# A change to a kernel

A Trainium2 kernel in raw Bass. Each change is traced through the code before it is run; then its result is given, and at the end why.

## The inputs

From the reference program:

~~~python
D_MODEL = 1024
BATCH = 1
SEQ = 256
DEPTH = 2
GRID_W = 64
CTX_LEN = 256
N_MIXERS = 2
N_HYENA = (DEPTH + N_MIXERS - 1) // N_MIXERS
N_MLSTM = DEPTH // N_MIXERS
N_SUB = 3
N_MOD = 3 * N_SUB
D_FF = 2816
NORM_EPS = 1e-6
POS_BASE = 10000.0
HY_ORDER = 2
HY_SHORT = 3
HY_EMB = 33
HY_BANDS = (HY_EMB - 1) // 2
HY_FILT_HIDDEN = 64
HY_DECAY_SLOW = -math.log(1e-2) / 1.5
HY_DECAY_FAST = -math.log(1e-2) / 0.3
ML_INNER = 2 * D_MODEL
ML_HEADS = 4
ML_HEAD_DIM = ML_INNER // ML_HEADS
ML_QKV_BLOCK = 4
ML_CONV = 3
ML_CHUNK = 64
ML_NORM_EPS = 1e-5
ML_FGATE_BIAS_LO = 3.0
ML_FGATE_BIAS_HI = 6.0
kernel_name = 'hyena_mlstm_macaron_dit'
~~~

The reference program's inputs, by name, type and shape:

~~~text
x: float32 [1, 256, 1024]
c: float32 [1, 1024]
ctx: float32 [1, 256, 1024]
c_ctx: float32 [1024]
ada_w: float32 [2, 1024, 9216]
ada_b: float32 [2, 9216]
norm_g: float32 [2, 3, 1024]
final_g: float32 [1024]
ffn_w_in: float32 [2, 2, 1024, 5632]
ffn_w_out: float32 [2, 2, 2816, 1024]
hy_w_in: float32 [1, 1024, 3072]
hy_b_in: float32 [1, 3072]
hy_conv_w: float32 [1, 3, 3072]
hy_conv_b: float32 [1, 3072]
hy_f_w1: float32 [1, 33, 64]
hy_f_b1: float32 [1, 64]
hy_f_w2: float32 [1, 64, 64]
hy_f_b2: float32 [1, 64]
hy_f_w3: float32 [1, 64, 4096]
hy_f_b3: float32 [1, 4096]
hy_f_freq: float32 [1, 2, 64]
hy_log_decay: float32 [1, 2, 2, 1024]
hy_skip: float32 [1, 2, 1024]
hy_w_out: float32 [1, 1024, 1024]
hy_b_out: float32 [1, 1024]
ml_w_up: float32 [1, 1024, 4096]
ml_conv_w: float32 [1, 3, 2048]
ml_conv_b: float32 [1, 2048]
ml_w_q: float32 [1, 512, 4, 4]
ml_w_k: float32 [1, 512, 4, 4]
ml_w_v: float32 [1, 512, 4, 4]
ml_w_gate: float32 [1, 6144, 16]
ml_b_gate: float32 [1, 16]
ml_norm_g: float32 [1, 2048]
ml_skip: float32 [1, 2048]
ml_w_down: float32 [1, 2048, 1024]
~~~

## The kernel

This version passes the check below. Parts that the changes do not touch are left out, as marked.

~~~python
import math
from contextlib import ExitStack
import numpy as np
import concourse.bass as bass
from concourse import mybir
F32 = mybir.dt.float32
F32R = mybir.dt.float32r
ALU = mybir.AluOpType
ACT = mybir.ActivationFunctionType
P = 128
D = 1024
KT = D // P
CTX = 256
LAT = 256
TOK = CTX + LAT
# ... lines 16 to 21 left out
INNER = 2 * D
HEADS = 4
DH = INNER // HEADS
HT = DH // P
IT = INNER // P
# ... lines 27 to 33 left out
ALLC, LATC = slice(0, TOK), slice(CTX, TOK)
SEQS = ((slice(0, CTX), 0), (slice(CTX, TOK), 1))
G_FFN = [0, 49, 82, 139]
G_HYIN, G_HYOUT, G_MLUP, G_MLDN = 33, 45, 115, 131
N_BLOCKS = 172
def column_places():
    at, n = {}, 0
    for name, k in (("norm_g", 48), ("final_g", 8), ("hy_b_in", 24), ("hy_conv_w", 72), ("hy_conv_b", 24),
# ... lines 42 to 48 stand in the diff
def build(nc, dram):
    at, n_vec = column_places()
    with ExitStack() as ctx:
        place = [-(-nc.sbuf_base // 64) * 64]
        def fixed(name, shape, dt=F32):
            n = int(np.prod(shape[1:])) * 4
            t = nc.alloc_sbuf_tensor_at(name, shape, dt, offset=place[0])
            place[0] += -(-n // 32) * 32
            return t
        def over(name, shape, offset, dt=F32):
            return nc.alloc_sbuf_tensor_at(name, shape, dt, offset=offset)
        def sem(name):
            return ctx.enter_context(nc.semaphore(name))
# ... lines 62 to 72 left out
        scr_at = place[0]
        scratch = fixed("scratch", [P, 24, TOK])
        tmp_at = place[0]
# ... lines 76 to 78 left out
        vec = fixed("vec", [P, n_vec])
        mods = fixed("mods", [P, 144, 2])
        mod_cols = mods[:].rearrange("p a b -> p (a b)")
        coef_a = fixed("coef_a", [P, NSUB, KT, 2])
        coef_g = fixed("coef_g", [P, NSUB, KT, 2])
        ident = fixed("ident", [P, P])
# ... lines 85 to 91 stand in the diff
            return vec[:, at[name] + i:at[name] + i + n]
        hidden = scratch
        silu_g = over("silu_g", [P, 2, TOK], tmp_at)
        ada_part = over("ada_part", [P, 512], tmp_at + 4096)
        cond_bc = over("cond_bc", [P, 2, D], ada_at)
        ada_w = over("ada_w", [P, 2, D], ada_at + 8192)
        ada_prod = over("ada_prod", [P, D], scr_at + FT * TOK * 4)
        nrm = scr_at + 32768
# ... lines 100 to 118 left out
        pad = over("pad", [P, 2, 2, 258], tmp_at)
# ... lines 120 to 123 left out
        pwa = over("pwa", [P, 2, 512], tmp_at)
        gb = over("gb", [P, KT, 2], tmp_at + 6144)
        gate_t = over("gate_t", [P, 4, 256], tmp_at)
        pwb = over("pwb", [P, 2, 512], tmp_at + 4096)
        wg4 = over("wg4", [P, 3, IT, 4, 16], kst_at)
        w4 = over("w4", [P, 3, IT, 4], kst_at + 24576)
# ... lines 130 to 136 stand in the diff
        zs = over("zs", [P, IT, LAT], scr_at + 32768)
        row_i = over("row_i", [P, 2, TOK], tmp_at)
        row_f = over("row_f", [P, 2, TOK], tmp_at + 4096)
        row_c = over("row_c", [P, 2, TOK], ada_at)
        row_d = over("row_d", [P, 2, TOK], ada_at + 4096)
        row_e = over("row_e", [P, 2, TOK], ada_at + 8192)
        row_g = over("row_g", [P, 2, TOK], ada_at + 12288)
# ... lines 144 to 149 stand in the diff
        pc = over("pc", [P, TOK], act_at + 20480)
        acols = over("acols", [P, 256], act_at + 22528)
        ym = over("ym", [P, IT, LAT], scr_at)
        out_sb = over("out_sb", [P, KT, LAT], scr_at)
        ps = ctx.enter_context(nc.psum_tensor("ps", [P, 8, 512], F32))
        s_const, s_tok, s_pos = sem("const_loaded"), sem("tokens_loaded"), sem("pos_loaded")
        s_mlp, s_fdft = sem("mlp_loaded"), sem("filter_dft_loaded")
        s_w3 = [sem(f"w3_loaded{u}") for u in range(4)]
        s_decay = [sem(f"decay_loaded{u}") for u in range(4)]
        s_dft, s_bdt, s_mask, s_out = sem("dft_loaded"), sem("gate_w_loaded"), sem("mask_loaded"), sem("out_stored")
        w_loaded = [sem("w_loaded0"), sem("w_loaded1")]
        w_hi_done, w_lo_done, w_used = sem("w_hi_done"), sem("w_lo_done"), sem("w_used")
        ada_loaded = [sem(f"ada_loaded{s}") for s in range(5)]
        ada_used, ada_evac, ada_cols, ada_mods = sem("ada_used"), sem("ada_evac"), sem("ada_cols"), sem("ada_mods")
        cond_zero, cond_ready = sem("cond_zero"), sem("cond_ready")
        cond_loaded, cond_rows = sem("cond_rows_loaded"), sem("cond_rows_ready")
        adaw_loaded = [sem("adaw_loaded0"), sem("adaw_loaded1")]
        adaw_used, scales_ready, gates_ready = sem("adaw_used"), sem("scales_ready"), sem("gates_ready")
        h_ready, sq_ready, ss_done, std_ready = sem("h_ready"), sem("sq_ready"), sem("ss_done"), sem("std_ready")
        rstd_ready, diag_ready, rb_ready = sem("rstd_ready"), sem("diag_ready"), sem("rb_ready")
        tn_ready, uhi_ready, u_ready = sem("tn_ready"), sem("uhi_ready"), sem("u_ready")
        sq_added, in_free = sem("sq_added"), sem("in_free")
        coef_a_ready, coef_g_ready = sem("coef_a_ready"), sem("coef_g_ready")
        silu_done, mul_done = sem("silu_done"), sem("mul_done")
        in_hi, in_lo, y_done = sem("in_hi"), sem("in_lo"), sem("y_done")
        f_pe, f_act, f_dve = sem("filter_pe"), sem("filter_act"), sem("filter_dve")
        pad_zero, pad_ready, conv_step = sem("pad_zero"), sem("pad_ready"), sem("conv_step")
        t_done, t_evac, fwd_done, fwd_evac = sem("t_done"), sem("t_evac"), sem("fwd_done"), sem("fwd_evac")
        pw_done, inv_done, z_done, hy_step = sem("pw_done"), sem("inv_done"), sem("z_done"), sem("hy_step")
        comb_step = sem("comb_step")
# ... lines 180 to 187 stand in the diff
            sem("rcol_done"), sem("rcol_ready"), sem("bc_done"), sem("a_dve"), sem("a_exp"))
        pt_done, pt_evac, pv_done, pv_evac, stat_done = (
            sem("pt_done"), sem("pt_evac"), sem("pv_done"), sem("pv_evac"), sem("stat_done"))
        hn_norm = sem("hn_norm")
        hn_std, hn_ready, hnt_done, ym_step, ym_ready = (
            sem("hn_std"), sem("hn_ready"), sem("hnt_done"), sem("ym_step"), sem("ym_ready"))
        out_ready = sem("out_ready")
# ... lines 195 to 202 left out
        ROW = {s: i + 1 for i, s in enumerate(
            ("zero", "gsum0", "gsum1", "i0", "f0", "i1", "f1", "abs", "lf", "cum0", "cum1", "cum2", "cum3", "g",
             "max0", "max1", "max2", "max3", "m"))}
        PE_F = {s: i + 1 for i, s in enumerate(
            ["mlp0", "mlp1", "taps0_0", "taps0_1", "taps1_0", "taps1_1",
             "re0_0", "re0_1", "im0_0", "im0_1", "sums0", "taps2_0", "taps2_1",
             "re1_0", "re1_1", "im1_0", "im1_1", "sums1", "taps3_0", "taps3_1",
# ... lines 210 to 225 stand in the diff
        @block.sync
        def _(sp):
            def load_w(g, i=0):
                if g >= 2:
                    sp.wait_ge(w_lo_done, g - 1 + 2 * i)
                src = dram["w_stream"][g] if isinstance(i, int) else \
                    dram["w_stream"][bass.ds(g + 2 * i, 1)].rearrange("a p n -> (a p) n")
                sp.dma_start(w_raw[:, g % 2, :], src).then_inc(w_loaded[g % 2], 16)
# ... lines 234 to 237 left out
            sp.dma_start(fsmall[:], dram["fsmall"]).then_inc(s_mlp, 16)
            sp.dma_start(vec[:], dram["vec"]).then_inc(s_mlp, 16)
            def filter_unit(u):
                if u >= 2:
                    sp.wait_ge(f_pe, PE_F[f"taps{u - 2}_1"])
                    sp.wait_ge(f_act, ACT_F[f"window{u - 2}"])
                sp.dma_start(w3aug[0:FILT + 1, u % 2], dram["w3aug"][u]).then_inc(s_w3[u], 16)
                sp.dma_start(edecay[:, u % 2].rearrange("p d c -> p (d c)"),
                             dram["log_decay"][u].to_broadcast([P, 1024])).then_inc(s_decay[u], 16)
            filter_unit(0)
            sp.dma_start(dft_f[:], dram["dft_f"]).then_inc(s_fdft, 16)
            sp.dma_start(ones[:], dram["ones"]).then_inc(s_const, 16)
            sp.dma_start(ident[:], dram["ident"]).then_inc(s_const, 16)
# ... lines 251 to 260 stand in the diff
            sp.dma_start(dft_h[:], dram["dft_f"]).then_inc(s_dft, 16)
            sp.dma_start(dft_i[:], dram["dft_i"]).then_inc(s_dft, 16)
            load_w(47)
            load_w(48)
            sp.wait_ge(pw_done, 8)
            for kind in range(3):
                sp.dma_start(wg4[:, kind], dram["wg4"][kind]).then_inc(s_bdt, 16)
            sp.dma_start(w4[:], dram["w4"]).then_inc(s_bdt, 16)
            load_pairs(49, 33)
            sp.wait_ge(adaw_used, 2 * ADA_TILES)
            sp.dma_start(bd[:, 0], dram["bd"][0]).then_inc(bd_loaded[0], 16)
# ... lines 272 to 282 stand in the diff
            sp.wait_ge(w_used, G_MLDN)
            sp.dma_start(mask[:], dram["mask"]).then_inc(s_mask, 16)
            load_pairs(133, 19)
            load_w(171)
            for k in (0, KT // 2):
                sp.wait_ge(out_ready, k + KT // 2)
                sp.dma_start(dram["out"][:, k:k + KT // 2], out_sb[:, k:k + KT // 2]).then_inc(s_out, 16)
# ... lines 290 to 295 stand in the diff
                pool.dma_start(ada_in[j % 5], dram["ada_stream"][j]).then_inc(ada_loaded[j % 5], 16)
            pool.wait_ge(ada_used, 2 * ADA_PAIRS)
            pool.dma_start(cond_bc[:].rearrange("p c k -> p (c k)"),
                           dram["cond_rows"].to_broadcast([P, 2 * D])).then_inc(cond_loaded, 16)
# ... lines 300 to 309 left out
            for it in range(8):
                hd, jt = it // 2, it % 2
                pool.wait_ge(sc_evac, hd + 1)
                pool.tensor_tensor(score_b[:, hd, jt], score[:, hd, jt, LATC], mask[:, 1, jt], ALU.mult).then_inc(masked, 1)
# ... lines 314 to 317 left out
        def _(act):
            def split_w(g, i=0):
                if g >= N_BLOCKS:
                    return
                act.wait_ge(w_loaded[g % 2], 16 * (g // 2 + 1) + 16 * i)
                if g >= 2:
                    act.wait_ge(w_used, g - 1 + 2 * i)
                act.activation(w_hi[:, g % 2, :], w_raw[:, g % 2, :], ACT.Copy).then_inc(w_hi_done, 1)
# ... lines 326 to 333 left out
            def root(n, cols):
                w = (cols.stop - cols.start) // P
                act.wait_ge(ss_done, n + 1)
                act.activation(cols4[:, 0, 0:w], ps[:, 0, 0:w], ACT.Sqrt, bias=col("eps_norm")).then_inc(std_ready, 1)
# ... lines 338 to 349 left out
            def ffn_in(f, cols, first_out):
                g0 = G_FFN[f]
                def step(p, i=0):
# ... lines 353 to 355 left out
                    act.activation(silu_g[:, :, cols], ps[:, 0:2, cols], ACT.Silu).then_inc(silu_done, 1)
# ... lines 357 to 364 left out
            def out_proj(o, cols, src, first_ready):
                g0, nb = OUT_BLOCKS[o], OUT_N[o]
                def split_in(b, i=0):
# ... lines 368 to 376 left out
                    act.activation(act_hi[:, s:s + 2, cols], src(b, i), ACT.Copy).then_inc(in_hi, 1)
# ... lines 378 to 390 left out
                    for b in range(2 * loops, nb - 1):
                        step(b)
                return first, rest
            act.wait_ge(s_mlp, 32)
# ... lines 395 to 401 stand in the diff
                act.wait_ge(s_decay[u], 16)
                e = edecay[:, u % 2]
                act.activation(e, e, ACT.Exp).then_inc(f_act, 1)
                act.wait_ge(f_act, ACT_F[f"decay{u}"])
                if u > 0:
                    act.wait_ge(f_dve, DVE_F[f"taps{u - 1}"])
# ... lines 408 to 411 left out
            def tap_squares(u):
                act.wait_ge(f_dve, DVE_F[f"taps{u}"])
                if u > 0:
                    act.wait_ge(f_pe, PE_F[f"sums{u - 1}"])
                act.activation(fsq[:], fk[:], ACT.Square).then_inc(f_act, 1)
            def token_squares(b):
                act.wait_ge(h_ready, 2 * b + 2)
                if b == 3:
                    act.wait_ge(f_dve, DVE_F["hadd0"])
                act.activation(hsq[:, (0, 1, 2, 1)[b]], h[:, 2 * b:2 * b + 2, :], ACT.Square).then_inc(f_act, 1)
            def spectrum_out(u, part):
                for m in range(2):
# ... lines 424 to 449 stand in the diff
            def ffn(f, n, cols):
                first, rest = out_proj(n, cols, hidden_tiles(cols), lambda e, b: e.wait_ge(in_free, 2 * f + b + 1))
                ffn_in(f, cols, first)
                rest()
                squares(n + 1, cols)
            affine(0, ALLC)
            split_w(1)
            spectrum_out(3, 1)
            act.wait_ge(f_pe, PE_F["sums3"])
            act.activation(rnorm[:].rearrange("p o c -> p (o c)"), ps[:, 5, 16:32], ACT.Sqrt,
                           bias=col("eps_filt")).then_inc(f_act, 1)
            act.wait_ge(cond_loaded, 16)
            act.activation(cond_bc[:], cond_bc[:], ACT.Silu).then_inc(cond_rows, 1)
# ... lines 463 to 465 left out
            def hy_in(j, i=0):
                for t in range(2):
                    tile = 2 * j + t
                    if tile == 0:
                        act.wait_ge(pad_zero, 1)
# ... lines 471 to 474 left out
                    act.activation(pad[:, t, :, 1:257],
                                   ps[:, 2 * (j % 2) + t, :].rearrange("p (s n) -> p s n", s=2), ACT.Identity,
                                   bias=vec[:, bass.ds(at["hy_b_in"] + tile + 4 * i, 1)]).then_inc(pad_ready, 1)
# ... lines 478 to 483 left out
            for st in range(8):
# ... lines 485 to 487 left out
                act.activation(zt[:, st % 2], ps[:, 6:8, :], ACT.Copy).then_inc(t_evac, 1)
# ... lines 489 to 491 left out
                act.activation(zf[:, (st + 1) % 2], ps[:, 0:4, :], ACT.Copy).then_inc(fwd_evac, 1)
# ... lines 493 to 502 left out
            ffn(2, 3, ALLC)
            affine(4, ALLC)
            split_w(G_MLUP + 1)
            for j in range(8):
                for t in range(2):
                    tile = 2 * j + t
                    if tile == 0:
                        act.wait_ge(pad_zero, 2)
# ... lines 511 to 534 stand in the diff
            act.wait_ge(xs_done, IT)
            def z_step(j, i=0, split=True):
                act.wait_ge(w_used, G_MLUP + 9 + j + 2 * i)
                act.activation(zs[:, bass.ds(2 * j + 4 * i, 2), :], ps[:, 2 * (j % 2):2 * (j % 2) + 2, LATC],
                               ACT.Silu).then_inc(z_evac, 1)
                if split:
                    split_w(G_MLUP + 10 + j, i)
# ... lines 542 to 544 left out
            act.activation(row_c[R], row_c[R], ACT.Exp, scale=-1.0).then_inc(row_act, 1)
            act.wait_ge(row_act, 1)
            act.activation(row_c[R], row_c[R], ACT.Ln, bias=col("one")[R]).then_inc(row_act, 1)
# ... lines 548 to 550 left out
            act.activation(row_c[R], row_d[R], ACT.Exp, scale=-1.0).then_inc(row_act, 1)
# ... lines 552 to 558 left out
            act.activation(acols[:, 16:32], ps[:, 6, 16:32], ACT.Copy).then_inc(rcol_ready, 1)
            act.wait_ge(rcol_ready, 1)
            def weights(it):
                hd, jt = it // 2, it % 2
                act.wait_ge(bc_done, hd + 1)
# ... lines 564 to 569 left out
            def values(it):
                act.wait_ge(pv_done, it + 1)
                act.activation(ht[it % 2][:, it // 2 * DH:(it // 2 + 1) * DH], ps[:, 7 - 7 * (it % 2), :],
                               ACT.Copy).then_inc(pv_evac, 1)
            def deviation(g):
                act.wait_ge(stat_done, 8 * (g + 1))
                act.activation(acols[:, 152 + 4 * g:156 + 4 * g],
                               acols[:, 64 + 8 * g:72 + 8 * g].rearrange("p (a b) -> p a b", b=2)[:, :, 1],
                               ACT.Sqrt, bias=col("eps_ml")).then_inc(hn_std, 1)
# ... lines 579 to 586 left out
            for it in range(8):
# ... lines 588 to 594 left out
                act.activation(pt[:, it % 2], ps[:, 6 - 5 * (it % 2), :].rearrange("p (a c) -> p a c", a=4),
                               ACT.Copy).then_inc(pt_evac, 1)
# ... lines 597 to 614 left out
        def _(dve):
            def split_w(g, i=0):
                if g >= N_BLOCKS:
                    return
                dve.wait_ge(w_hi_done, g + 1 + 2 * i)
                dve.tensor_tensor(w_lo[:, g % 2, :], w_raw[:, g % 2, :], w_hi[:, g % 2, :].bitcast(F32),
                                  ALU.subtract).then_inc(w_lo_done, 1)
# ... lines 622 to 626 left out
            def ada_bias(q):
                dve.wait_ge(ada_cols, q + 1)
                b = vec[:, bass.ds(at["ada_b"] + 4 * q, 4)].rearrange("p (a b) -> p a b", b=1)
                dve.tensor_tensor(mods[:, bass.ds(4 * q, 4), :], ps[:, 5, 0:8].rearrange("p (a b) -> p a b", b=2),
                                  b.to_broadcast([P, 4, 2]), ALU.add).then_inc(ada_mods, 1)
# ... lines 632 to 792 left out
            dve.memset(fmlp[FILT:FILT + 1, 3, :], 1.0).then_inc(f_dve, 1)
            dve.wait_ge(s_mlp, 32)
# ... lines 795 to 801 left out
            for stage in range(2):
                n = DVE_F[f"arg{stage}_0"] - 1
                dve.wait_ge(f_pe, PE_F[f"mlp{stage}"])
                bias = col("f_b1" if stage == 0 else "f_b2")[0:FILT]
                dve.tensor_scalar(X, ps[0:FILT, 2, 0:256], bias, col("f_freq", stage)[0:FILT],
                                  ALU.add, ALU.mult).then_inc(f_dve, 1)
                dve.wait_ge(f_dve, n + 1)
                dve.tensor_scalar(N, X, 1.0 / two_pi, magic, ALU.mult, ALU.add).then_inc(f_dve, 1)
                dve.wait_ge(f_dve, n + 2)
                dve.tensor_scalar(N, N, magic, None, ALU.subtract).then_inc(f_dve, 1)
                dve.wait_ge(f_dve, n + 3)
                dve.scalar_tensor_tensor(X, N, -c1, X, ALU.mult, ALU.add).then_inc(f_dve, 1)
                dve.wait_ge(f_dve, n + 4)
                dve.scalar_tensor_tensor(X, N, -c2, X, ALU.mult, ALU.add).then_inc(f_dve, 1)
                dve.wait_ge(f_dve, n + 5)
                dve.scalar_tensor_tensor(X, N, -c3, X, ALU.mult, ALU.add).then_inc(f_dve, 1)
                dve.wait_ge(f_dve, n + 6)
                dve.tensor_scalar(X, X, pi32, -pi32, ALU.min, ALU.max).then_inc(f_dve, 1)
            def taps(u):
                dve.wait_ge(f_act, ACT_F[f"window{u}"])
                if u > 0:
                    dve.wait_ge(f_act, ACT_F[f"squares{u - 1}"])
                for t in range(2):
                    dve.wait_ge(f_pe, PE_F[f"taps{u}_{t}"])
                    dve.tensor_tensor(fk[:, 0, t], ps[:, 2 * t, :], window[:, 0, t], ALU.mult)
                    last = dve.scalar_tensor_tensor(fk[:, 1, t], ps[:, 2 * t + 1, :], col("tap_mask", t),
                                                    window[:, 1, t], ALU.mult, ALU.mult)
                last.then_inc(f_dve, 1)
            def sum_diff(u):
                dve.wait_ge(f_dve, DVE_F[f"taps{u}"])
                if u > 0:
                    dve.wait_ge(f_pe, PE_F[f"im{u - 1}_1"])
                dve.tensor_tensor(fsd[:, 0], fk[:, 0], fk[:, 1], ALU.add).then_inc(f_dve, 1)
                dve.tensor_tensor(fsd[:, 1], fk[:, 0], fk[:, 1], ALU.subtract).then_inc(f_dve, 1)
            def add_taps(u):
                dve.wait_ge(f_act, ACT_F[f"squares{u}"])
                dve.tensor_tensor(fsq[:, 0], fsq[:, 0], fsq[:, 1], ALU.add).then_inc(f_dve, 1)
                dve.wait_ge(f_dve, DVE_F[f"half{u}"])
                dve.tensor_tensor(fsq[:, 0, 0], fsq[:, 0, 0], fsq[:, 0, 1], ALU.add).then_inc(f_dve, 1)
            def add_token_squares(b):
                dve.wait_ge(f_act, ACT_F[f"hsq{b}"])
                if b > 1:
                    dve.wait_ge(f_dve, DVE_F[f"hadd{b - 2}"])
                dve.tensor_tensor(hsq[:, 0], hsq[:, 0], hsq[:, (0, 1, 2, 1)[b]], ALU.add).then_inc(f_dve, 1)
# ... lines 846 to 848 left out
            ada_bias(0)
            add_taps(0)
            taps(1)
            dve.wait_ge(s_tok, 16)
            dve.wait_ge(s_pos, 16)
            for m in range(KT):
# ... lines 855 to 876 stand in the diff
            add_taps(3)
            scaled(0, ALLC)
            split_w(1)
            dve.wait_ge(f_act, ACT_F["std"])
            dve.reciprocal(rnorm[:], rnorm[:]).then_inc(f_dve, 1)
            ffn(0, 0, ALLC, c0=0, n_ada=NFI)
            norm(1, ALLC)
            split_w(G_HYIN + 1)
            dve.memset(pad[:], 0.0).then_inc(pad_zero, 1)
            def conv(dst, t, w0, wn, b0, tile, i, per, step_sem):
# ... lines 887 to 889 left out
                dve.tensor_scalar(dst, pad[:, t, :, 1:257], c(w0 + wn), c(b0), ALU.mult, ALU.add).then_inc(step_sem, 1)
                dve.wait_ge(step_sem, n + 1)
                dve.scalar_tensor_tensor(dst, pad[:, t, :, 0:256], c(w0), dst, ALU.mult, ALU.add).then_inc(step_sem, 1)
# ... lines 893 to 982 left out
            for kind in range(3):
                ins = dve.tensor_tensor(wg4[:, kind, :, 0], wg4[:, kind, :, 0], wg4[:, kind, :, 1], ALU.add)
            ins.then_inc(comb_step, 1)
            dve.wait_ge(comb_step, 3)
            dve.tensor_tensor(w_comb[:, :, 0], wg4[:, 0, :, 0], wg4[:, 1, :, 0], ALU.add)
            dve.tensor_copy(w_comb[:, :, 1], wg4[:, 2, :, 0]).then_inc(comb_step, 1)
            ffn(2, 3, ALLC, c0=104, n_ada=6)
# ... lines 990 to 1018 stand in the diff
                dve.tensor_scalar(row_f[R, dr], ps[R, 5 + 2 * dr, :], col("b_gate", 2 * dr + 1)[R], None,
                                  ALU.add).then_inc(row_dve, 1)
            dve.wait_ge(row_dve, ROW["f1"])
            dve.scalar_tensor_tensor(row_c[R], row_f[R], -1.0, row_f[R], ALU.mult, ALU.max).then_inc(row_dve, 1)
            dve.wait_ge(row_act, 2)
            dve.scalar_tensor_tensor(row_f[R], row_f[R], 0.0, row_c[R], ALU.min, ALU.subtract).then_inc(row_dve, 1)
# ... lines 1025 to 1040 left out
            dve.tensor_tensor(row_g[R], row_i[R], row_d[R], ALU.subtract).then_inc(row_dve, 1)
# ... lines 1042 to 1044 left out
            dve.tensor_tensor(row_d[R], row_d[R], row_e[R], ALU.add).then_inc(row_dve, 1)
# ... lines 1046 to 1048 left out
            dve.wait_ge(sc_evac, HEADS)
# ... lines 1050 to 1064 left out
            def gate_heads(g, halves):
                dve.wait_ge(z_evac, 8)
                for half in halves:
                    c0 = 8 * g + 4 * half
                    for ct in range(c0, c0 + 4):
                        dve.wait_ge(hnt_done, (ct | 1) + 1)
                        dve.scalar_tensor_tensor(ym[:, ct, :], ps[:, 2 + ct // 2 % 4, ct % 2 * 256:ct % 2 * 256 + 256],
                                                 col("ml_norm_g", ct), xs[:, ct, :], ALU.mult, ALU.add).then_inc(ym_step, 1)
                    dve.wait_ge(ym_step, c0 + 4)
                    dve.tensor_tensor(ym[:, c0:c0 + 4], ym[:, c0:c0 + 4], zs[:, c0:c0 + 4], ALU.mult).then_inc(ym_ready, 1)
            for it in range(8):
                hd, jt = it // 2, it % 2
# ... lines 1077 to 1095 left out
                dve.tensor_tensor(rd, rd, rc[:, 1, :, jt, hd], ALU.max).then_inc(a_dve, 1)
# ... lines 1097 to 1124 left out
        def _(pe):
# ... lines 1126 to 1174 left out
            def ada_turn(q):
                pe.wait_ge(ada_evac, q + 1)
                if not isinstance(q, int) or q > 0:
                    pe.wait_ge(ada_mods, q)
                for t in range(4):
                    mm = pe.matmul(ps[:, 5, 2 * t:2 * t + 2], ada_part[:, t * P:t * P + P], col("cond_sel", 0, 2),
                                   start=True, stop=True)
                mm.then_inc(ada_cols, 1)
            def square_sums(n, cols):
                if n == 0:
                    pe.wait_ge(f_dve, DVE_F["hsum"])
                else:
                    pe.wait_ge(sq_added, 7 * (n - 1) + KT - 1)
                for t in range((cols.stop - cols.start) // P):
                    c = slice(cols.start + t * P, cols.start + t * P + P)
                    mm = pe.matmul(ps[:, 0, t:t + 1], sq_sum[:, c], col("mean_w"), start=True, stop=True)
                mm.then_inc(ss_done, 1)
            def rms_rows(n, cols):
# ... lines 1193 to 1273 left out
            pe.wait_ge(s_mlp, 32)
# ... lines 1275 to 1277 left out
            pe.wait_ge(f_act, ACT_F["sin0"])
            pe.matmul(ps[0:FILT, 2, 0:256], fsmall[0:FILT, FILT + 256:FILT + 320], fmlp[0:FILT, 2, :],
                      start=True, stop=True).then_inc(f_pe, 1)
            def taps(u):
                if u == 0:
                    pe.wait_ge(f_act, ACT_F["sin1"])
                else:
                    pe.wait_ge(f_dve, DVE_F[f"taps{u - 1}"])
                pe.wait_ge(s_w3[u], 16)
                for t in range(2):
                    for dr in range(2):
                        mm = pe.matmul(ps[:, 2 * t + dr, :], fmlp[0:FILT + 1, 3, t * P:t * P + P],
                                       w3aug[0:FILT + 1, u % 2, dr], start=True, stop=True)
                    mm.then_inc(f_pe, 1)
            def spectrum(u, part):
                pe.wait_ge(f_dve, DVE_F[("sum", "diff")[part] + str(u)])
# ... lines 1294 to 1304 left out
            def sums(u):
                pe.wait_ge(f_dve, DVE_F[f"all{u}"])
# ... lines 1307 to 1314 left out
            taps(1)
            ada_turn(0)
            for u in range(2):
                spectrum(u, 0)
                spectrum(u, 1)
                sums(u)
                ada_pair(u + 1)
# ... lines 1322 to 1329 stand in the diff
            ada_turn(3)
            pe.wait_ge(s_const, 32)
            rms_rows(0, ALLC)
            spectrum(3, 1)
            sums(3)
            ffn_in(0, 0, ALLC)
            out_proj(0, ALLC)
# ... lines 1337 to 1345 left out
            def turn(st):
# ... lines 1347 to 1355 left out
                for t in range(2):
                    for ct in range(4):
                        n0 = s * 256 + t * P
# ... lines 1359 to 1390 left out
            out_proj(1, ALLC)
            ffn_in(1, 2, ALLC)
            out_proj(2, ALLC)
            ffn_in(2, 3, ALLC)
            out_proj(3, ALLC)
            def up(j):
                if 2 <= j <= 9:
# ... lines 1398 to 1452 stand in the diff
            with pe.Fori(0, 3) as i:
                z_block(2, i)
                z_block(3, i)
            def spread(hd):
                if hd >= 2:
                    pe.wait_ge(a_exp, 4 * (hd - 1))
                for dr in range(2):
                    mm = pe.matmul(ps[:, 4 - 2 * (hd % 2) + dr, :], ident[R, hd:hd + 1].to_broadcast([HEADS, P]),
# ... lines 1461 to 1481 left out
            def turn_h(g):
                pe.wait_ge(a_exp, 16)
                for ct in range(8 * g, 8 * g + 8):
                    pe.wait_ge(hn_norm, 2 * (ct // HT + 1))
# ... lines 1486 to 1493 left out
            for it in range(8):
                hd = it // 2
# ... lines 1496 to 1534 left out
def lay_out(x, c, ctx, c_ctx, ada_w, ada_b, norm_g, final_g, ffn_w_in, ffn_w_out, hy_w_in, hy_b_in, hy_conv_w,
# ... lines 1536 to 1540 left out
    at, n_vec = column_places()
# ... lines 1542 to 1560 left out
    vec = np.zeros((P, n_vec), f)
# ... lines 1562 to 1585 left out
    vec[:, at["eps_norm"]] = NORM_EPS
    vec[:, at["eps_ml"]] = 1e-5
    vec[:, at["eps_filt"]] = 1e-12
    vec[:, at["neg_t"]:at["neg_t"] + 2] = -const["t_norm"].reshape(2, P).T
    vec[:, at["tap_mask"]:at["tap_mask"] + 2] = 1.0
    vec[0, at["tap_mask"]] = 0.0
    vec[:, at["one"]] = 1.0
# ... lines 1593 to 1598 stand in the diff
    fsmall[:FILT, FILT + 256:FILT + 320] = hy_f_w2[0]
    tokens = np.concatenate([np.asarray(ctx)[0], np.asarray(x)[0]]).T.reshape(KT, P, TOK).transpose(1, 0, 2)
    def diagonal(w):
        w = np.asarray(w)[0].reshape(IT, 32, 4, 4)
        out = np.zeros((IT, 32, 4, 32, 4), f)
# ... lines 1604 to 1610 stand in the diff
    wg4 = wg4.transpose(0, 2, 1, 3, 4)
    return {
        "w_stream": w_stream, "ada_stream": ada_stream[:2 * ADA_PAIRS], "ada_rows": ada_rows,
        "cond_rows": cond_rows, "vec": vec, "ident": np.eye(P, dtype=f),
# ... lines 1615 to 1631 left out
~~~

## The check

Each version is built for the chip and then run in the instruction-level simulator with its race detector on. The run must end, and the outputs must be finite and agree with the reference within bounds. A version can fail by a data race, a semaphore race, a deadlock, NaN or inf, wrong values, a read of memory that it has not written, or a refusal by the build. The simulator fills memory that was never written with NaN and refuses most reads of bytes that still belong to an earlier tile.

## Change 1, to the kernel above

~~~diff
--- before.py
+++ after.py
@@ -42,7 +42,7 @@
                     ("hy_skip", 16), ("hy_b_out", 8), ("ml_conv_w", 48), ("ml_conv_b", 16), ("ml_norm_g", 16),
                     ("ml_skip", 16), ("ada_b", 144), ("cond", 16), ("f_freq", 2), ("f_b1", 1), ("f_b2", 1),
                     ("b_gate", 4), ("mean_w", 1), ("eps_norm", 1), ("eps_ml", 1), ("eps_filt", 1),
-                    ("neg_t", 2), ("tap_mask", 2), ("one", 1), ("cond_sel", 2), ("warm", 1)):
+                    ("neg_t", 2), ("tap_mask", 2), ("one", 1), ("cond_sel", 2), ("gate_sel", 16), ("warm", 1)):
         at[name] = n
         n += k
     return at, n
@@ -85,7 +85,6 @@
         ones = fixed("ones", [P, P])
         cols4 = fixed("cols4", [P, 2, 4])
         cond_pad = fixed("cond_pad", [P, KT, 32])
-        w_comb = fixed("w_comb", [P, IT, 2, 16])
         rnorm = fixed("rnorm", [P, 2, KT])
         assert place[0] <= nc.sbuf_usable_end, place[0] - nc.sbuf_usable_end
         def col(name, i=0, n=1):
@@ -130,7 +129,7 @@
         v_tok = over("v_tok", [P, 4, INNER], kst_at)
         score = over("score", [P, HEADS, 2, TOK], scr_at)
         xs = over("xs", [P, IT, LAT], scr_at + 16384)
-        k_head = over("k_head", [P, HT, TOK], scr_at + 32768)
+        xc_head = over("xc_head", [P, HT, TOK], scr_at + 32768)
         q_head = over("q_head", [P, HT, LAT], scr_at + 40960)
         xc = over("xc", [P, 2, TOK], scr_at + 45056)
         bd = over("bd", [P, 2, HT, 3, P], ada_at)
@@ -144,6 +143,7 @@
         gsum = over("gsum", [P, TOK], ada_at + 12288)
         mask = over("mask", [P, 2, 2, LAT], act_at)
         pd = [over("pd0", [P, 2, TOK], act_at + 4096), over("pd1", [P, 2, TOK], ada_at + 4096)]
+        w_comb = over("w_comb", [P, IT, 2, 16], tmp_at + 4160)
         score_b = over("score_b", [P, HEADS, 2, LAT], tmp_at)
         ht = [over(f"ht{j}", [P, INNER], act_at + 8192 + 16384 * j) for j in range(2)]
         pt = over("pt", [P, 2, 4, P], act_at + 16384)
@@ -180,8 +180,8 @@
         masked = sem("masked")
         bd_loaded = [sem("bd_loaded0"), sem("bd_loaded1")]
         xm_ready, xc_step, xc_ready, xs_done = sem("xm_ready"), sem("xc_step"), sem("xc_ready"), sem("xs_done")
-        kq_done, kq_evac, v_done, v_evac, qkv_done = (
-            sem("kq_done"), sem("kq_evac"), sem("v_done"), sem("v_evac"), sem("qkv_done"))
+        m_done, m_evac, q_done, q_evac = sem("m_done"), sem("m_evac"), sem("q_done"), sem("q_evac")
+        v_done, v_evac, gates_out = sem("v_done"), sem("v_evac"), sem("gates_out")
         sc_done, sc_evac, z_evac = sem("sc_done"), sem("sc_evac"), sem("z_evac")
         sel_done, row_act, row_dve = sem("sel_done"), sem("row_act"), sem("row_dve")
         rcol_done, rcol_ready, bc_done, a_dve, a_exp = (
@@ -210,16 +210,16 @@
              "re2_0", "re2_1", "im2_0", "im2_1", "sums2",
              "re3_0", "re3_1", "im3_0", "im3_1", "sums3"])}
         ACT_F = {s: i + 1 for i, s in enumerate(
-            ["sin0", "sin1", "decay0", "window0", "squares0", "decay1", "window1",
-             "re0_0", "re0_1", "im0_0", "im0_1", "decay2", "window2", "squares1", "hsq0", "hsq1",
-             "re1_0", "re1_1", "im1_0", "im1_1", "decay3", "window3", "squares2", "hsq2", "hsq3",
+            ["sin0", "decay0", "window0", "sin1", "squares0", "decay1", "window1",
+             "re0_0", "re0_1", "im0_0", "im0_1", "hsq0", "hsq1", "decay2", "window2", "squares1",
+             "re1_0", "re1_1", "im1_0", "im1_1", "decay3", "window3", "hsq2", "hsq3", "squares2",
              "re2_0", "re2_1", "im2_0", "im2_1", "squares3",
              "re3_0", "re3_1", "im3_0", "im3_1", "std"])}
         DVE_F = {s: i + 1 for i, s in enumerate(
             ["ones_row"] + [f"arg{g}_{k}" for g in range(2) for k in range(7)]
-            + ["taps0", "sum0", "diff0", "half0", "all0", "taps1", "sum1", "diff1", "half1", "all1",
-               "taps2", "hadd0", "sum2", "diff2", "half2", "all2",
-               "taps3", "hadd1", "hadd2", "hsum", "sum3", "diff3", "half3", "all3", "rstd"])}
+            + ["taps0", "sum0", "diff0", "half0", "all0", "taps1", "sum1", "diff1", "hadd0", "half1", "all1",
+               "taps2", "sum2", "diff2", "hadd1", "hadd2", "hsum", "half2", "all2",
+               "taps3", "sum3", "diff3", "half3", "all3", "rstd"])}
         A_STEPS = 9
         R = slice(0, HEADS)
         block = ctx.enter_context(nc.Block())
@@ -251,10 +251,10 @@
             filter_unit(1)
             sp.dma_start(h[:], dram["tokens"]).then_inc(s_tok, 16)
             sp.dma_start(pos[:], dram["pos"]).then_inc(s_pos, 16)
+            filter_unit(2)
             load_w(0)
+            filter_unit(3)
             load_w(1)
-            filter_unit(2)
-            filter_unit(3)
             load_pairs(2, 22)
             load_w(46)
             sp.wait_ge(w_used, G_HYOUT)
@@ -272,11 +272,11 @@
             sp.dma_start(bd[:, 1], dram["bd"][1]).then_inc(bd_loaded[1], 16)
             for g in range(115, 121):
                 load_w(g)
-            sp.wait_ge(qkv_done, 4)
+            sp.wait_ge(v_done, 4)
             sp.dma_start(bd[:, 0], dram["bd"][2]).then_inc(bd_loaded[0], 16)
             for g in range(121, 124):
                 load_w(g)
-            sp.wait_ge(qkv_done, 8)
+            sp.wait_ge(v_done, 8)
             sp.dma_start(bd[:, 1], dram["bd"][3]).then_inc(bd_loaded[1], 16)
             load_pairs(124, 4)
             load_w(132)
@@ -290,6 +290,7 @@
             sp.wait_ge(s_out, 32)
         @block.gpsimd
         def _(pool):
+            pool.wait_ge(s_mlp, 32)
             for j in range(2 * ADA_PAIRS):
                 if j >= 5:
                     pool.wait_ge(ada_used, j - 4)
@@ -395,7 +396,7 @@
             act.wait_ge(cond_zero, 1)
             act.activation(cond_pad[:, :, 0:2], col("cond", 0, 16).rearrange("p (k c) -> p k c", c=2),
                            ACT.Silu).then_inc(cond_ready, 1)
-            for stage in range(2):
+            def sine(stage):
                 act.wait_ge(f_dve, DVE_F[f"arg{stage}_6"])
                 act.activation(fmlp[0:FILT, 2 + stage, :], fmlp[0:FILT, 0, :], ACT.Sin).then_inc(f_act, 1)
             def windows(u):
@@ -424,26 +425,29 @@
                     act.wait_ge(f_pe, PE_F[f"{('re', 'im')[part]}{u}_{m}"])
                     act.activation(kst[:, u // 2, 2 * part + m, u % 2 * 512:u % 2 * 512 + 512], ps[:, 6 + m, :],
                                    ACT.Copy).then_inc(f_act, 1)
+            sine(0)
             windows(0)
+            sine(1)
             tap_squares(0)
             windows(1)
             spectrum_out(0, 0)
             spectrum_out(0, 1)
+            token_squares(0)
+            token_squares(1)
             windows(2)
             tap_squares(1)
-            token_squares(0)
-            token_squares(1)
             spectrum_out(1, 0)
             spectrum_out(1, 1)
             windows(3)
-            tap_squares(2)
+            act.activation(col("warm"), col("one"), ACT.Sqrt)
             token_squares(2)
             token_squares(3)
+            tap_squares(2)
             spectrum_out(2, 0)
+            split_w(0)
             spectrum_out(2, 1)
+            root(0, ALLC)
             tap_squares(3)
-            split_w(0)
-            root(0, ALLC)
             spectrum_out(3, 0)
             def hidden_tiles(cols):
                 return lambda b, i: hidden[:, bass.ds(2 * b + 4 * i, 2), cols]
@@ -511,24 +515,37 @@
                     if t == 0:
                         act.wait_ge(w_used, G_MLUP + j + 1)
                     if j > 0:
-                        act.wait_ge(qkv_done, tile - 1)
+                        act.wait_ge(v_done, 2 * j)
                     act.activation(pad[:, t, :, 1:257],
                                    ps[:, 2 * (j % 2) + t, :].rearrange("p (s n) -> p s n", s=2),
                                    ACT.Copy).then_inc(xm_ready, 1)
+                if j % 2 == 0:
+                    act.wait_ge(m_done, j // 2 + 1)
+                    act.activation(bd[:, j // 2 % 2, :, 0, :], ps[:, 6, :].rearrange("p (a c) -> p a c", a=HT),
+                                   ACT.Copy).then_inc(m_evac, 1)
                 split_w(G_MLUP + j + 2)
                 for t in range(2):
-                    act.wait_ge(xc_step, 3 * (2 * j + t) + 3)
-                    act.activation(xc[:, t, :], xc[:, t, :], ACT.Silu).then_inc(xc_ready, 1)
+                    tile = 2 * j + t
+                    act.wait_ge(xc_step, 3 * tile + 3)
+                    if tile >= HT:
+                        act.wait_ge(xs_done, tile - HT + 1)
+                    act.activation(xc_head[:, tile % HT, :], xc[:, t, :], ACT.Silu).then_inc(xc_ready, 1)
                 for t in range(2):
                     tile = 2 * j + t
-                    act.wait_ge(kq_done, tile + 1)
-                    act.activation(q_head[:, tile % HT, :], ps[:, 5, 0:LAT], ACT.Copy)
-                    act.activation(k_head[:, tile % HT, :], ps[:, 4, :], ACT.Copy).then_inc(kq_evac, 1)
+                    act.wait_ge(q_done, tile + 1)
+                    act.activation(q_head[:, tile % HT, :], ps[:, 4 + t, 0:LAT], ACT.Copy).then_inc(q_evac, 1)
+                for t in range(2):
+                    tile = 2 * j + t
                     act.wait_ge(v_done, tile + 1)
                     act.activation(v_tok[:, :, tile * P:tile * P + P],
                                    ps[:, 6, :].rearrange("p (a c) -> p a c", a=4), ACT.Copy).then_inc(v_evac, 1)
                 if j == 7:
                     split_w(G_MLUP + 10)
+                    act.wait_ge(v_done, IT)
+                    act.wait_ge(pad_zero, 3)
+                    for g in (2, 3):
+                        act.activation(gsum[32 * g:32 * g + 16, :], ps[32 * g:32 * g + 16, 7, :],
+                                       ACT.Copy).then_inc(gates_out, 1)
                 if j % 2:
                     act.wait_ge(sc_done, j // 2 + 1)
                     act.activation(score[:, j // 2], ps[:, 4:6, :], ACT.Copy, scale=DH ** -0.5).then_inc(sc_evac, 1)
@@ -855,22 +872,22 @@
                 dve.tensor_tensor(h[:, m, LATC], h[:, m, LATC], pos[:, m, :], ALU.add).then_inc(h_ready, 1)
             sum_diff(1)
             ada_copy(1)
+            add_token_squares(1)
             ada_bias(1)
             add_taps(1)
             taps(2)
-            add_token_squares(1)
             sum_diff(2)
             ada_copy(2)
-            ada_bias(2)
-            add_taps(2)
-            taps(3)
             add_token_squares(2)
             add_token_squares(3)
             dve.wait_ge(f_dve, DVE_F["hadd2"])
             dve.tensor_tensor(sq_sum[:], hsq[:, 0, 0], hsq[:, 0, 1], ALU.add).then_inc(f_dve, 1)
+            ada_bias(2)
+            add_taps(2)
+            taps(3)
+            split_w(0)
             sum_diff(3)
             ada_copy(3)
-            split_w(0)
             rms_diag(0, ALLC)
             ada_bias(3)
             scales(0)
@@ -990,29 +1007,30 @@
             norm(4, ALLC)
             split_w(G_MLUP + 1)
             dve.memset(pad[:], 0.0).then_inc(pad_zero, 1)
+            dve.memset(gsum[:], 0.0).then_inc(pad_zero, 1)
             for j in range(8):
                 for t in range(2):
                     tile = 2 * j + t
                     dve.wait_ge(xm_ready, tile + 1)
                     if j > 0:
-                        dve.wait_ge(qkv_done, tile - 1)
-                        dve.wait_ge(xs_done, tile - 1)
+                        dve.wait_ge(xc_ready, tile - 1)
                     dst = xc[:, t, :].rearrange("p (s n) -> p s n", s=2)
                     conv(dst, t, at["ml_conv_w"], 16, at["ml_conv_b"], tile, 0, 0, xc_step)
                 split_w(G_MLUP + j + 2)
                 for t in range(2):
                     tile = 2 * j + t
                     dve.wait_ge(xc_ready, tile + 1)
-                    dve.tensor_scalar(xs[:, tile, :], xc[:, t, LATC], col("ml_skip", tile), None,
+                    dve.tensor_scalar(xs[:, tile, :], xc_head[:, tile % HT, LATC], col("ml_skip", tile), None,
                                       ALU.mult).then_inc(xs_done, 1)
             split_w(G_MLUP + 10)
-            dve.wait_ge(qkv_done, IT)
+            dve.wait_ge(v_done, IT)
             dve.memset(cond_pad[:], 0.0).then_inc(row_dve, 1)
             zeros = cond_pad[R].rearrange("p k c -> p (k c)")
+            dve.wait_ge(pad_zero, 3)
             for g in range(2):
                 dve.tensor_copy(gsum[32 * g:32 * g + 16, :], ps[32 * g:32 * g + 16, 7, :]).then_inc(row_dve, 1)
             split_w(G_MLUP + 11)
-            dve.wait_ge(sel_done, 2)
+            dve.wait_ge(sel_done, 1)
             for dr in range(2):
                 dve.tensor_scalar(row_i[R, dr], ps[R, 4 + 2 * dr, :], col("b_gate", 2 * dr)[R], None,
                                   ALU.add).then_inc(row_dve, 1)
@@ -1322,8 +1340,8 @@
                 taps(u + 2)
                 ada_turn(u + 1)
             spectrum(2, 0)
+            square_sums(0, ALLC)
             spectrum(2, 1)
-            square_sums(0, ALLC)
             ada_pair(3)
             sums(2)
             spectrum(3, 0)
@@ -1398,55 +1416,65 @@
                     pe.wait_ge(xm_ready, 2 * j - 2)
                 in_block(G_MLUP + j, 0, 2 * (j % 2), ALLC if j < 8 else LATC, 4 if j == 0 else None)
             pe.wait_ge(comb_step, 4)
+            def head_matrix(hd):
+                pe.wait_ge(bd_loaded[hd % 2], 16 * (hd // 2 + 1))
+                if hd > 0:
+                    pe.wait_ge(v_evac, HT * hd)
+                for k in range(HT):
+                    b = bd[:, hd % 2, k]
+                    mm = pe.matmul(ps[:, 6, k * P:k * P + P], b[:, 0], b[:, 1], start=True, stop=True)
+                mm.then_inc(m_done, 1)
+            def values(j, t):
+                tile = 2 * j + t
+                pe.wait_ge(v_evac, tile)
+                for s in range(4):
+                    n0 = 1 + (s % 2) * P
+                    mm = pe.matmul(ps[:, 6, s * P:s * P + P], pad[:, t, s // 2, n0:n0 + P],
+                                   bd[:, tile // HT % 2, tile % HT, 2], start=True, stop=True)
+                mm.then_inc(v_done, 1)
             def qkv(j):
+                hd = j // 2
+                if j % 2 == 0:
+                    pe.wait_ge(m_evac, hd + 1)
+                    if hd > 0:
+                        pe.wait_ge(sc_evac, hd)
                 for t in range(2):
                     tile = 2 * j + t
-                    hd, ht_i = tile // HT, tile % HT
-                    b = bd[:, hd % 2, ht_i]
-                    if ht_i == 0:
-                        pe.wait_ge(bd_loaded[hd % 2], 16 * (hd // 2 + 1))
-                        if hd > 0:
-                            pe.wait_ge(sc_evac, hd)
                     pe.wait_ge(xc_ready, tile + 1)
-                    if tile > 0:
-                        pe.wait_ge(kq_evac, tile)
-                    pe.matmul(ps[:, 5, 0:LAT], b[:, 0], xc[:, t, LATC], start=True, stop=True)
-                    pe.matmul(ps[:, 4, :], b[:, 1], xc[:, t, :], start=True, stop=True).then_inc(kq_done, 1)
-                    if tile > 0:
-                        pe.wait_ge(v_evac, tile)
-                    for s in range(4):
-                        n0 = 1 + (s % 2) * P
-                        mm = pe.matmul(ps[:, 6, s * P:s * P + P], pad[:, t, s // 2, n0:n0 + P], b[:, 2],
-                                       start=True, stop=True)
-                    mm.then_inc(v_done, 1)
-                    pe.matmul(ps[0:16, 7, :], w_comb[:, tile, 0, :], xc[:, t, :], start=tile == 0, stop=tile == IT - 1,
-                              skip_group_check=True)
-                    pe.matmul(ps[32:48, 7, :], w_comb[:, tile, 1, :], pad[:, t, :, 1:257], start=tile == 0,
-                              stop=tile == IT - 1, skip_group_check=True).then_inc(qkv_done, 1)
+                    if tile >= 2:
+                        pe.wait_ge(q_evac, tile - 1)
+                    pe.matmul(ps[:, 4 + t, 0:LAT], bd[:, hd % 2, tile % HT, 0], xc_head[:, tile % HT, LATC],
+                              start=True, stop=True).then_inc(q_done, 1)
+                values(j, 0)
+                for t in range(2):
+                    tile = 2 * j + t
+                    for kind, x in enumerate((xc_head[:, tile % HT, :], pad[:, t, :, 1:257])):
+                        g = 64 * t + 32 * kind
+                        pe.matmul(ps[g:g + 16, 7, :], w_comb[:, tile, kind, :], x, start=j == 0, stop=j == 7,
+                                  skip_group_check=True)
+                values(j, 1)
             up(0)
             for j in range(8):
+                if j % 2 == 0:
+                    head_matrix(j // 2)
                 up(j + 1)
                 qkv(j)
                 if j % 2:
                     hd = j // 2
-                    pe.wait_ge(kq_evac, HT * (hd + 1))
+                    pe.wait_ge(q_evac, HT * (hd + 1))
                     for jt in range(2):
                         for k in range(HT):
-                            mm = pe.matmul(ps[:, 4 + jt, :], q_head[:, k, jt * P:jt * P + P], k_head[:, k, :],
+                            mm = pe.matmul(ps[:, 4 + jt, :], q_head[:, k, jt * P:jt * P + P], xc_head[:, k, :],
                                            start=k == 0, stop=k == HT - 1)
                     mm.then_inc(sc_done, 1)
             up(9)
             pe.wait_ge(row_dve, ROW["gsum1"])
+            pe.wait_ge(gates_out, 2)
             pe.wait_ge(sc_evac, HEADS)
             pe.wait_ge(v_evac, IT)
-            for g in range(2):
-                if g == 1:
-                    pe.wait_ge(sel_done, 1)
-                for r in range(4):
-                    a = slice(32 * g, 32 * g + 16)
-                    mm = pe.matmul(ps[R, 4 + r, :], ident[a, 32 * g + 4 * r:32 * g + 4 * r + 4], gsum[a, :],
-                                   start=g == 0, stop=g == 1)
-                mm.then_inc(sel_done, 1)
+            for r in range(4):
+                mm = pe.matmul(ps[R, 4 + r, :], col("gate_sel", 4 * r, 4), gsum[:], start=True, stop=True)
+            mm.then_inc(sel_done, 1)
             def z_block(j, i):
                 pe.wait_ge(z_evac, j - 1 + 2 * i)
                 in_block(G_MLUP + 8 + j, i, 2 * (j % 2), LATC)
@@ -1593,6 +1621,9 @@
     for g in range(4):
         for cd in range(2):
             vec[32 * g + cd, at["cond_sel"] + cd] = 1.0
+    for g in range(4):
+        for k in range(16):
+            vec[32 * g + k, at["gate_sel"] + k] = 1.0
     fsmall = np.zeros((P, 384), f)
     fsmall[:EMB, 0:FILT] = hy_f_w1[0]
     fsmall[:EMB, FILT:FILT + 256] = const["feats"].T
@@ -1604,7 +1635,7 @@
         for b in range(32):
             out[:, b, :, b, :] = w[:, b]
         return out.reshape(IT, P, P)
-    diag3 = np.stack([diagonal(w) for w in (ml_w_q, ml_w_k, ml_w_v)])
+    diag3 = np.stack([diagonal(ml_w_q).transpose(0, 2, 1), diagonal(ml_w_k).transpose(0, 2, 1), diagonal(ml_w_v)])
     bd = diag3.reshape(3, HEADS, HT, P, P).transpose(1, 3, 2, 0, 4)
     w4 = np.stack([np.asarray(w)[0].reshape(IT, P, 4) for w in (ml_w_q, ml_w_k, ml_w_v)]).transpose(2, 0, 1, 3)
     wg4 = np.repeat(np.asarray(ml_w_gate)[0].reshape(3, IT, 32, 1, 4, 16), 4, axis=3).reshape(3, IT, P, 4, 16)
~~~

### Trace

1. The diff, hunk by hunk.
- `gate_sel`: 16 new columns in `vec`.
- `w_comb`: fixed buffer becomes an overlay at `tmp_at + 4160`.
- `k_head` becomes `xc_head` at the same place and shape.
- Semaphores: `kq_*` and `qkv_done` become `m_*`, `q_*`, `gates_out`; `v_done` takes over waits.
- `ACT_F` and `DVE_F` orders change.
- SP: `filter_unit(2)` and `filter_unit(3)` move ahead of weight loads; `bd` reloads wait on `v_done`.
- Pool: waits `s_mlp` first.
- ACT filter phase: `sine`, `token_squares`, `tap_squares`, `split_w(0)`, `root` move; a warm Sqrt is added.
- ACT mLSTM loop: M evacuated from bank 6 into `bd`, q from banks 4 and 5, two gate copies from bank 7.
- DVE filter phase: token squares and `hsum` move ahead of `taps(3)`.
- DVE mLSTM: `gsum` memset, new waits.
- PE: `square_sums(0)` moves between `spectrum(2, 0)` and `spectrum(2, 1)`; the qkv code is rewritten; the gate selection becomes four matmuls.
- Host: `gate_sel` filled, q and k diagonals transposed.

2. Do the counter tables match program order? ACT: `sine(0)`, `windows(0)` (decay0, window0), `sine(1)`, squares0, decay1, window1, four spectrum copies, hsq0, hsq1, decay2, window2, squares1, re1/im1, decay3, window3, hsq2, hsq3, squares2, re2/im2, squares3. The warm Sqrt and `split_w(0)` do not increment `f_act`. This equals `ACT_F`. DVE after taps1: sum1, diff1, hadd0, half1, all1, taps2, sum2, diff2, hadd1, hadd2, hsum, half2, all2, taps3, sum3, diff3, half3, all3. This equals `DVE_F`.

3. Does any producer wait on a later step of its own consumer in the filter phase? `windows(3)` needs DVE taps2; hsq2 needs `h_ready` 6; hsq3 needs hadd0, which now precedes taps2. `taps(3)` needs window3 and squares2, both ahead of it. `filter_unit(3)` needs `taps1_1` and window1, neither of which needs weight block 0 or 1. No cycle appears in the printed waits.

4. What did the old place of `hsum` order? `square_sums(0)` waits only `pe.wait_ge(f_dve, DVE_F["hsum"])`, then writes `ps[:, 0, t:t + 1]` for t = 0 to 3, that is bank 0, columns 0 to 3, all 128 partitions. The filter taps also use bank 0: PE `taps(u)` writes `ps[:, 2 * t + dr, :]`, banks 0 to 3. In the PE loop, u = 1 issues `taps(3)`, so before `spectrum(2, 0)` banks 0 to 3 already hold the taps of unit 3.

5. Who reads those taps, and when? DVE `taps(3)` reads `ps[:, 2 * t, :]`; for t = 0 that is the whole of bank 0. In the old `DVE_F`, taps3 stood before hadd1, hadd2 and hsum, so a PE wait for hsum implied that the read was over. In the new order DVE issues `sum_diff(2)`, `ada_copy(2)`, hadd1, hadd2, hsum, `ada_bias(2)`, `add_taps(2)`, and only then `taps(3)`. The value `DVE_F["hsum"]` is reached two increments (half2, all2) before all2 even ends and three before taps3.

6. Does another wait close it? On PE the new sequence is `taps(3)`, `ada_turn(2)`, `spectrum(2, 0)`, `square_sums(0, ALLC)`. `ada_turn(2)` waits `ada_evac` 3, from `ada_copy(2)`, which precedes hsum. `spectrum(2, 0)` prints a wait for sum2, also earlier. Part of its body is left out; nothing printed there names taps3. On DVE, `taps(3)` waits window3, squares2 and PE `taps3_t`; none is issued behind `square_sums(0)`. So PE's write and DVE's read of `ps[:, 0, 0:4]` have no order between them. In practice the write tends to come first: DVE still has `ada_bias(2)` and `add_taps(2)` to run, and the latter waits for squares2. The first four taps columns would then be replaced by token mean squares.

7. The bank itself is also shared at that moment: a TensorE write and a VectorE read of bank 0 in the same quadrants. The Trainium skill's PSUM page says such a pair is not arbitrated and raises a collision, so even disjoint columns would need a semaphore. Here the columns are the same.

8. Remaining places: the q and k algebra. `head_matrix` forms `b[:, 0].T @ b[:, 1]`; with the transposed host blocks this is Wq Wkᵀ. q then is Mᵀx, and the score is xᵀWq Wkᵀx, as before. The gates take `w_comb` from `w4`, which is not transposed.

9. `w_comb` spans 4160 to 6208 of tmp. `pad` ends at 2·2·258·4 = 4128, and `silu_g` at 4096. `ada_part` (4096 to 6144) belongs to the early conditioning: DVE's `ada_bias(3)` waits `ada_cols` 4, which follows PE's last read of it, before DVE's first `ffn`. `pwb` is finished by `pw_done` 8, which precedes the `wg4` load. `gb` overlaps the last 64 bytes; its uses are left out. `row_f` is written after `sel_done`, behind the last gate matmul.

10. Is `xc_head` overwritten while in use? ACT waits `xs_done` tile − 3 for DVE's read, and has already waited `sc_done` for the previous head, which covers PE's q, gate and score reads. `bd` slot 0 is reloaded after `v_done` 4, behind head 0's q matmuls in PE order.

11. Gate copies: DVE takes quadrants 0 and 1 of bank 7, ACT quadrants 2 and 3, and different quadrants may be accessed together by the skill's PSUM page. Both writers of `gsum` wait `pad_zero` 3, after its memset; PE waits both sets of copies. The selection columns then add the four groups, with the other rows zero.

12. Weighing: the attention rewrite holds in the printed lines. The moved `hsum` removes the only visible order between DVE's read of unit 3's taps in bank 0 and PE's `square_sums(0)` write there. It is met early, in the filter phase, and wrong filter values would only follow from it. The forecast is a data race on PSUM bank 0.

Verdict before the run: it fails with a data race (chance of passing: 4 in 100).

### Result

The version failed with a data race.

~~~text
PsumBankConflict: PSUM bank conflict (core 0): DVE READ(ps) and the earlier PE WRITE(ps) both use PSUM bank 0, partitions 0-31, and nothing orders them: the earlier instruction is PE instruction #103 and engine DVE is only synchronized with PE instructions through #95.
Prior Instruction I-4418 :  PE Matmult out=[dt.float32@ps_set+3:[[4096, 128], [1, 1]]] in=[dt.float32@vec_57_set+464:[[492, 128], [1, 1]], dt.float32@sq_sum_74_set+384:[[512, 128], [1, 128]]] start_tensor_calc=True stop_tensor_calc=True tile_size=(128, 128) tile_position=(0, 0)  update:S[ss_done]++1
Current Instruction I-1860 : DVE TensorTensor wait:S[filter_pe]>=19 out=[dt.float32@fk_82_set:[[2048, 128], [1, 512]]] in=[dt.float32@ps_set:[[4096, 128], [1, 512]], dt.float32@window_80_set:[[2048, 128], [1, 512]]] op=AluOpType.mult 
~~~

## Trying a fix

Steps 4 to 6 found this. PE #103 writes `@ps_set+3`, the last `square_sums(0)` column. DVE waits `filter_pe` 19, `taps3_0`, and reads bank 0, ordered only through PE #95. `hsum` is count 32, `taps3` 35: waiting for 35 covers both.

~~~diff
--- before.py
+++ after.py
@@ -1201,5 +1201,5 @@
             def square_sums(n, cols):
                 if n == 0:
-                    pe.wait_ge(f_dve, DVE_F["hsum"])
+                    pe.wait_ge(f_dve, DVE_F["taps3"])
                 else:
                     pe.wait_ge(sq_added, 7 * (n - 1) + KT - 1)
~~~

The wait puts the bank 0 write behind DVE's last read of unit 3's taps, and behind `hsum`. No printed wait makes a cycle: `taps(3)` on DVE needs `window3`, `squares2`, `ada_cols` 3 and `taps3_t`, all reachable before PE stops. The main risk is a fault hidden until now, such as the new `w_comb` overlay, whose last 64 bytes lie under `gb`, or overlays in left-out lines. The rewritten attention waits recount correctly. Chance of passing: 84 in 100.

The patched version passed the check.

The run confirms that counting to `taps3` orders the pair and that no deadlock follows; it was not run on a chip. The patch cures the fault and keeps the change's order. It gives up the overlap of `square_sums(0)`, and of `spectrum(2, 1)` issued behind it, with DVE's `add_taps(2)` and `taps(3)`. Putting `ada_bias(2)`, `add_taps(2)` and `taps(3)` back ahead of `hadd1`, in DVE's code and in `DVE_F`, would be another place, untested.

## Why change 1 failed

A count that PE waits for frees bank 0 only if DVE's last read of the bank comes at or before it. Before the change `taps3` stood ahead of `hsum` in `DVE_F`, which protected the taps. A chip would be harmed too: the Trainium skill's PSUM page says a TensorE write and a VectorE read of one bank and quadrant at once raise an error and spoil the read. Even without overlap, a write landing first replaces four tap columns (not run).

The trace in hindsight. The forecast of the failure was right. Steps 4 to 6 decided it, and the order in the message, write then read, agrees with step 6's guess that the write tends to come first. Step 1 is loose on SP: `filter_unit(2)` moves ahead of both `load_w(0)` and `load_w(1)`, but `filter_unit(3)` only ahead of `load_w(1)`; the verdict does not rest on it. The doubt over the left-out body of `spectrum` is settled: nothing there ordered the pair. Step 9 left `gb` open on left-out lines; the patched version keeps that overlay, so the check found no fault in it.

To carry over. When a producer step is moved earlier in a counted order, list every buffer whose release the waiters took from that count: here a wait for hsum also stood for the taps3 read of PSUM bank 0.
